# A change to a kernel

A Trainium2 kernel in raw Bass. Each change is traced through the code before it is run; then its result is given, and at the end why.

## The inputs

From the reference program:

~~~python
D_MODEL = 1024
BATCH = 1
SEQ = 512
DEPTH = 1
DEC_BATCH = 1
DEC_SEQ = 512
PAST_LEN = 128
MEM_LEN = 256
MLA_HEADS = 8
QK_NOPE_DIM = 64
QK_ROPE_DIM = 32
V_HEAD_DIM = 64
Q_LORA_RANK = 384
KV_LORA_RANK = 256
MLA_WIDTH = MLA_HEADS * V_HEAD_DIM
FNET_GROUPS = 4
FNET_GROUP_DIM = 128
FNET_WIDTH = FNET_GROUPS * FNET_GROUP_DIM
MIX_WIDTH = MLA_WIDTH + FNET_WIDTH
IN_WIDTH = Q_LORA_RANK + KV_LORA_RANK + QK_ROPE_DIM + FNET_WIDTH
XATTN_HEADS = 4
XATTN_HEAD_DIM = D_MODEL // XATTN_HEADS
D_FF = -(-8 * D_MODEL // (3 * 256)) * 256
ROPE_BASE = 10000.0
Q_BLOCK = 128
NORM_EPS = 1e-6
kernel_name = "hymba_mla_fnet_memory_encoder"
_drawn_inputs = setup_inputs
def setup_inputs(seed: int = 0) -> dict:
    key = jax.random.key(seed)
    ks = jax.random.split(key, 24)
    f32 = jnp.float32
    def w(k, shape, fan_in):
        return jax.random.normal(k, shape, f32) * (fan_in ** -0.5)
    def gain(k, shape):
        return 1.0 + 0.01 * jax.random.normal(k, shape, f32)
    L = DEPTH
    return {
        "x_prompt": jax.random.normal(ks[0], (BATCH, SEQ, D_MODEL), f32),
        "x_sample": jax.random.normal(ks[1], (DEC_BATCH, DEC_SEQ, D_MODEL), f32),
        "mem_prompt": jax.random.normal(ks[2], (BATCH, MEM_LEN, D_MODEL), f32),
        "mem_sample": jax.random.normal(ks[3], (DEC_BATCH, MEM_LEN, D_MODEL), f32),
        "ln_mix_g": gain(ks[4], (L, D_MODEL)),
        "w_in": w(ks[5], (L, D_MODEL, IN_WIDTH), D_MODEL),
        "q_norm_g": gain(ks[6], (L, Q_LORA_RANK)),
        "w_uq": w(ks[7], (L, Q_LORA_RANK, MLA_HEADS * (QK_NOPE_DIM + QK_ROPE_DIM)), Q_LORA_RANK),
        "kv_norm_g": gain(ks[8], (L, KV_LORA_RANK)),
        "w_ukv": w(ks[9], (L, KV_LORA_RANK, MLA_HEADS * (QK_NOPE_DIM + V_HEAD_DIM)), KV_LORA_RANK),
        "w_fnet": w(ks[10], (L, FNET_GROUPS, FNET_GROUP_DIM, FNET_GROUP_DIM), FNET_GROUP_DIM),
        "w_out": w(ks[11], (L, MIX_WIDTH, D_MODEL), MIX_WIDTH),
        "ln_x_g": gain(ks[12], (L, D_MODEL)),
        "mem_norm_g": gain(ks[13], (L, D_MODEL)),
        "w_xq": w(ks[14], (L, D_MODEL, D_MODEL), D_MODEL),
        "w_xkv": w(ks[15], (L, D_MODEL, 2 * D_MODEL), D_MODEL),
        "w_xo": w(ks[16], (L, D_MODEL, D_MODEL), D_MODEL),
        "ln_ffn_g": gain(ks[17], (L, D_MODEL)),
        "w_gate_up": w(ks[18], (L, D_MODEL, 2 * D_FF), D_MODEL),
        "w_down": w(ks[19], (L, D_FF, D_MODEL), D_FF),
        "final_norm_g": gain(ks[20], (D_MODEL,)),
    }
def setup_inputs(seed=0):
    import zlib
    import numpy as np
    out = dict(_drawn_inputs(seed))
    spreads = {}
    factors = {'ln_mix_g': 8.0,
     'q_norm_g': 8.0,
     'kv_norm_g': 8.0,
     'ln_x_g': 8.0,
     'mem_norm_g': 8.0,
     'ln_ffn_g': 8.0,
     'final_norm_g': 5.908}
    for name, (base, spread) in spreads.items():
        noise = np.random.default_rng([zlib.crc32(name.encode()), seed]).standard_normal(out[name].shape)
        drawn = base * np.exp(spread * noise) if base else spread * noise
        out[name] = __import__('jax').numpy.asarray(drawn.astype(out[name].dtype))
    for name, factor in factors.items():
        out[name] = (out[name] * factor).astype(out[name].dtype)
    return out
~~~

## The kernel

This version passes the check below. Parts that the changes do not touch are left out, as marked.

~~~python
from contextlib import ExitStack
import numpy as np
import concourse.bass as bass
from concourse import mybir
F32 = mybir.dt.float32
F32R = mybir.dt.float32r
ALU = mybir.AluOpType
ACT = mybir.ActivationFunctionType
AX = mybir.AxisListType
ds = bass.ds
P = 128
BANK = 512
BANKS = 8
RING = 6
EPS = 1e-6
class Count:
    def __init__(self, sem, per, bias=0):
        self.sem, self.per, self.bias = sem, per, bias
    def at(self, g, n):
        return self.bias + g * self.per + n
# ... lines 21 to 56 left out
def build(nc, x, x_t, mem, tables, ln_pair, ln_cols, w_in, q_norm_g, w_q, kv_norm_g, w_k, w_v, w_fnet, w_out, ln_x_g,
          mem_norm_g, w_xq, w_xkv, w_xo, w_gate_up, w_down, final_norm_g, y):
    G, S, D = x.shape
    M = mem.shape[1]
    QR, KR = w_q.shape[0], w_v.shape[0]
    FG, FD = w_fnet.shape[0], w_fnet.shape[1]
    FW = FG * FD
    ROPE = w_in.shape[1] - QR - KR - FW
    HALF = ROPE // 2
    HEADS = 8
    DV = w_v.shape[1] // HEADS
# ... lines 68 to 72 left out
    T = S // P
# ... lines 74 to 77 left out
    CQ, CK = QR // P, KR // P
    PAIRS = HEADS // 2
    FT = FF // P
    CHUNKS = FT // 2
    ROOT = 4
    assert (T, FG, DV, ROOT, KD) == (4, 4, 64, T, 8) and NOPE + 2 * ROPE == 2 * DV == P and FD == P and CHUNKS % 2 == 1
    OUT_ROWS = [(k + PAIRS) % KD for k in range(KD)]
    tiles, pass_end = [], {}
    W = {}
    TEN = {}
# ... lines 88 to 94 stand in the diff
             ("xk0", 4, (w_xkv, KD, 0, BANK)), ("n2t0", 2, None), ("xk1", 4, (w_xkv, KD, BANK, BANK)),
             ("n2t1", 2, None), ("xv0", MT, (w_xkv, KD, D, BANK)), ("n2t2", 2, None), ("n2t3", 2, None),
             ("xv1", MT, (w_xkv, KD, D + BANK, BANK)),
             ("xq0", 4, (w_xq, KD, 0, BANK)), ("xq1", 4, (w_xq, KD, BANK, BANK)),
             ("xo0", T, (w_xo, KD, 0, BANK)), ("xo1", T, (w_xo, KD, BANK, BANK))]
    tenancies = 0
    for name, count, product in order:
        TEN[name] = tenancies
        tenancies += count
# ... lines 104 to 115 left out
    FULL = ("Q0", "K0", "v0", "v1", "v2", "v3", "Q1", "Q2", "K1", "Q3", "Q4", "K2", "Q5", "Q6", "K3", "Q7")
    FREE = ("Q0", "K0", "v0", "v1", "v2", "v3", "Q1", "Q2", "Q3", "K1", "Q4", "Q5", "K2", "Q6", "Q7", "K3")
    for name, product in (("vv", "v3"), ("kA", "K1"), ("q0", "Q3"), ("kB", "K3"), ("q1", "Q7")):
# ... lines 119 to 140 left out
    with ctx:
        nc_base = (nc.sbuf_base + 63) // 64 * 64
        K = 1024
        def at(name, kb, shape, dt=F32):
            return nc.alloc_sbuf_tensor_at(name, shape, dt, offset=nc_base + int(kb * K))
        def sem(name):
            return ctx.enter_context(nc.semaphore(name))
# ... lines 148 to 151 left out
        ident = at("ident", 68, [P, P])
# ... lines 153 to 155 left out
        dft_hi = at("dft_hi", 70, [P, 2, 4, P], F32R)
        dft_lo = at("dft_lo", 74, [P, 2, 4, P], F32R)
        cw_hi = at("cw_hi", 78, [P, FG, 2, P], F32R)
        cw_lo = at("cw_lo", 82, [P, FG, 2, P], F32R)
        act_hi = at("act_hi", 86, [P, KD, S], F32R)
        act_lo = at("act_lo", 102, [P, KD, S], F32R)
        R = 118
        dft_raw = at("dft_raw", R + 77, [P, 2, 4, P])
        chan_raw = at("chan_raw", R + 81, [P, 2, P])
        fnet_raw = at("fnet_raw", R + 82, [P, FG, P])
# ... lines 166 to 171 left out
        u_t = at("u_t", R + 0, [P, FG, S])
        v_f = at("v_f", R + 8, [P, FG, S])
        v_hi = at("v_hi", R + 16, [P, FG, S], F32R)
        v_lo = at("v_lo", R + 24, [P, FG, S], F32R)
        f_hi = at("f_hi", R + 32, [P, FG, 4, 2, P], F32R)
# ... lines 177 to 196 stand in the diff
        pt_lo = at("pt_lo", R + 78, [P, 3, S], F32R)
        y_n = at("y_n", R + 84, [P, 2, S])
        max_diag = [act[:, PAIRS - 1, :].rearrange("p (t q) -> p t q", q=P) for act in (act_hi, act_lo)]
# ... lines 200 to 235 left out
        ps = ctx.enter_context(nc.psum_tensor("ps", [P, BANKS, BANK], F32))
# ... lines 237 to 250 left out
        psum_full = Count(sem("psum_full"), tenancies, 8)
        psum_free = Count(sem("psum_free"), tenancies, 1)
# ... lines 253 to 258 left out
        dft_ready = sem("dft_ready")
# ... lines 260 to 278 left out
        v_ready_f = Count(sem("v_ready_f"), FG)
        v_hi_done = Count(sem("v_hi_done"), FG)
        v_ready = Count(sem("v_ready"), FG)
        u_even = Count(sem("u_even"), FG)
        o1_copied = Count(sem("o1_copied"), FG)
# ... lines 284 to 289 stand in the diff
        minus_set = sem("minus_set")
        kr_full = Count(sem("kr_full"), 1)
        kr_hi = Count(sem("kr_hi"), 2)
# ... lines 293 to 299 left out
        k_lo = Count(sem("k_lo"), PAIRS)
# ... lines 301 to 307 left out
        y_recip = Count(sem("y_recip"), 2 * PAIRS)
        y_scaled = Count(sem("y_scaled"), PAIRS)
        y_hi = Count(sem("y_hi"), PAIRS)
        y_lo = Count(sem("y_lo"), PAIRS)
# ... lines 312 to 367 left out
        xo_full = Count(sem("xo_full"), 2 * XH)
        xo_hi = Count(sem("xo_hi"), 2 * XH)
        xo_free = Count(sem("xo_free"), 2 * XH)
# ... lines 371 to 377 stand in the diff
            n += count
        hi_done.per = n
        scale = float(DQ) ** -0.5
        xscale = float(XD) ** -0.5
        def wait_tile_used(eng, g, w):
            if w in pass_end:
                eng.wait_ge(psum_full.sem, psum_full.at(g, pass_end[w]))
# ... lines 385 to 423 left out
            n = WD_LOADS.index((j, c))
            return wd_in[n % WD_RING], n // WD_RING + 1
        def wd_tile(i, c):
# ... lines 427 to 432 stand in the diff
        Q_BANK, K_BANK = 0, 7
        A_BANK = 5
        B_BANK = (1, 2)
        Y_BANK = (3, 4)
        V_BANK = B_BANK + Y_BANK
        assert TEN["out0"] % BANKS == TEN["vv"] % BANKS == TEN["xq0"] % BANKS == TEN["xo0"] % BANKS == 5
        def full(g, name):
            return psum_full.sem, psum_full.at(g, TEN["vv"] + FULL.index(name) + 1)
        def free(g, name):
            return psum_free.sem, psum_free.at(g, TEN["vv"] + FREE.index(name) + 1)
        def half_rows(j):
            return slice(j * DV, (j + 1) * DV)
        CW_BANK = BANKS - 2
        ROW_BANK = CW_BANK - 1
        K1 = [0, 2, 1, 3]
        block = ctx.enter_context(nc.Block())
        @block.sync
        def _(sp):
# ... lines 451 to 460 left out
            for k in range(KD):
# ... lines 462 to 471 left out
                if k == 5:
                    sp.dma_start(ident[:], tables[:, 0:P]).then_inc(ident_in, 16)
# ... lines 474 to 481 left out
            for g in range(G):
                sp.wait_ge(psum_full.sem, psum_full.at(g, -2 * T + 1))
                sp.dma_start(c_gain[:, 0:QR], q_norm_g.partition_broadcast(P)).then_inc(cgain_in, 16)
                sp.dma_start(c_gain[:, QR:QR + KR], kv_norm_g.partition_broadcast(P)).then_inc(cgain_in, 16)
                for w in range(KD + 4 if g == 0 else 0, W["out0"] + 2 * RING):
                    load_tile(g, w)
                    if w == W["q1"]:
                        sp.wait_ge(psum_full.sem, psum_full.at(g, FA[FG - 1] + 2))
# ... lines 490 to 494 left out
                sp.wait_ge(y_lo.sem, y_lo.at(g, PAIRS))
# ... lines 496 to 510 left out
            sp.wait_ge(psum_full.sem, psum_full.at(G, -2 * T + 1))
# ... lines 512 to 548 left out
            sp.wait_ge(psum_free.sem, psum_free.at(G, 0))
# ... lines 550 to 604 left out
        def _(pool):
# ... lines 606 to 620 left out
            def odd_lo(g, c):
                pool.wait_ge(fodd_hi.sem, fodd_hi.at(g, c + 1))
                sub(f_lo[:, c, 2:4].rearrange("p k r c -> p (k r) c"), f_odd[:, c % 2],
                    f_hi[:, c, 2:4].rearrange("p k r c -> p (k r) c")).then_inc(f_ready.sem, 1)
            def rotate_key(g):
                pool.wait_ge(psum_free.sem, psum_free.at(g, TEN["z1"] + T))
                a, b = z[:, :, QR + KR:QR + KR + HALF], z[:, :, QR + KR + HALF:ZW]
                cos, sin = rope[:, 0], rope[:, 1]
                for i, (u, v) in enumerate(((a, cos), (b, sin), (b, cos), (a, sin))):
                    nc.gpsimd.tensor_tensor(k_rot[:, i], u, v, ALU.mult).then_inc(krot.sem, 1)
                pool.wait_ge(krot.sem, krot.at(g, 4))
                for i in range(4):
                    nc.gpsimd.tensor_tensor(k_st[:, :, i, 0:HALF], k_rot[:, 0], k_rot[:, 1],
                                            ALU.subtract).then_inc(krot.sem, 1)
                    nc.gpsimd.tensor_tensor(k_st[:, :, i, HALF:ROPE], k_rot[:, 2], k_rot[:, 3],
                                            ALU.add).then_inc(krot.sem, 1)
# ... lines 637 to 639 left out
            def prob_lo(g, n):
                pool.wait_ge(p_hi.sem, p_hi.at(g, n + 1))
                sub(pt_lo[:, n % 3, :], prob[:, n % 2, :], pt_hi[:, n % 3, :]).then_inc(p_lo.sem, 1)
# ... lines 643 to 645 left out
            for g in range(G):
                weights_lo(g, "u")
                for i in range(2):
                    weights_lo(g, f"z{i}", 0, 4)
                    if g == 0 and i == 0:
                        pool.wait_ge(const_mid, 1)
                        sub(dft_lo[:], dft_raw[:], dft_hi[:]).then_inc(dft_ready, 1)
                    odd_lo(g, 2 * i)
# ... lines 654 to 663 stand in the diff
                for h in range(HEADS):
                    for b in range(T):
                        if b == 0 and h + 1 < HEADS:
# ... lines 667 to 673 left out
                pair_lo(g, PAIRS - 1)
# ... lines 675 to 680 left out
            for f in range(KD):
                p, k = ("P1", "P2")[f // 4], f % 4
                pool.wait_ge(psum_free.sem, psum_free.at(G, NORM3 + f + 1))
# ... lines 684 to 735 left out
        def _(act):
            def copy(out, in_):
                return nc.scalar.activation(out, in_, ACT.Copy)
            act.wait_ge(eps_set, 1)
            nc.scalar.activation(stats[:, 27:28], eps, ACT.Sqrt)
            def weight_hi(g, w):
# ... lines 742 to 744 left out
                copy(w_hi[:, s, 0:n], w_raw[:, s, 0:n]).then_inc(w_hi_done.sem, 1)
# ... lines 746 to 759 left out
            def hi_out(g, ten, out, in_):
                act.wait_ge(psum_full.sem, psum_full.at(g, ten + 1))
                copy(out, in_).then_inc(hi_done.sem, 1)
            def bank(ten, n=BANK):
                return ps[:, ten % BANKS, 0:n]
# ... lines 765 to 771 left out
            def key_rope_hi(g):
                act.wait_ge(kr_full.sem, kr_full.at(g, 1))
                for j in range(2):
                    copy(kt_hi[half_rows(1 - j), j, :], ps[half_rows(1 - j), A_BANK, :]).then_inc(kr_hi.sem, 1)
            def query_hi(g, h):
# ... lines 777 to 779 left out
                copy(qt_hi[:, h % 2, :], q_f[:]).then_inc(q_hi.sem, 1)
            def key_hi(g, h):
# ... lines 782 to 785 left out
                copy(kt_hi[o, h % 2, :], ps[o, K_BANK, :]).then_inc(k_hi.sem, 1)
            def value_hi(g, t):
                act.wait_ge(*full(g, f"v{t}"))
                copy(v_hi_st[:, t, :, 0:3:2, :],
                     ps[:, V_BANK[t], :].rearrange("p (q j d) -> p q j d", j=2, d=DV)).then_inc(hi_done.sem, 1)
            def prob_out(g, n):
# ... lines 792 to 799 left out
                copy(pt_hi[:, n % 3, :], prob[:, n % 2, :]).then_inc(p_hi.sem, 1)
            def sums_out(g, h):
# ... lines 802 to 804 left out
                copy(y_n[half_rows(h % 2), h // 2 % 2, :], ps[half_rows(1 - h % 2), Y_BANK[h % 2], :]).then_inc(y_sums.sem, 1)
            def pair_hi(g, p):
                act.wait_ge(y_scaled.sem, y_scaled.at(g, p + 1))
                copy(act_hi[:, p, :], y_n[:, p % 2, :]).then_inc(y_hi.sem, 1)
# ... lines 809 to 829 left out
            for g in range(G):
                weights_hi(g, "u", KD - RING if g == 0 else 0, KD - 1)
                act.wait_ge(row_full, g + 1)
                copy(rstd_row[:], ps[:, ROW_BANK, :]).then_inc(row_copied, 1)
                weights_hi(g, "u", KD - 1, KD)
                if g == 0:
                    act.wait_ge(cw_full, 2)
                    for a in range(2):
                        copy(cw_hi[:, :, a, :], ps[:, CW_BANK + a, :].rearrange("p (g d) -> p g d", g=FG)
                             ).then_inc(cw_hi_done, 1)
                    act.wait_ge(const_in, 2 * 16)
                    copy(dft_hi[:], dft_raw[:]).then_inc(const_mid, 1)
                for c in range(FG):
                    act.wait_ge(v_ready_f.sem, v_ready_f.at(g, c + 1))
                    copy(v_hi[:, c, :], v_f[:, c, :]).then_inc(v_hi_done.sem, 1)
                    weights_hi(g, "z0", c, c + 1)
                def fourier_in(c):
                    ten = FA[c]
                    hi_out(g, ten, f_hi[:, c, 0:2].rearrange("p k r c -> p (k r c)"), bank(ten))
                    act.wait_ge(psum_free.sem, psum_free.at(g, ten + 2))
                    copy(f_hi[:, c, 2:4].rearrange("p k r c -> p (k r) c"), f_odd[:, c % 2]).then_inc(fodd_hi.sem, 1)
                def fourier_out(c):
                    ten = FB[c]
                    hi_out(g, ten, act_hi[:, 4 + c, :].rearrange("p (n k) -> p k n", k=ROOT),
                           tile4(ten))
                for i in range(2):
                    if i == 1:
                        act.wait_ge(psum_free.sem, psum_free.at(g, TEN["z0"] + T))
                        for t in range(T):
                            weights_hi(g, "z1", t, t + 1)
                            square(g, t, z[:, t, 0:QR], c_junk[:, 0:QR], T + t, QR)
                        root(g, T, T, T)
                    fourier_in(2 * i)
# ... lines 863 to 876 stand in the diff
                key_hi(g, 1)
                act.wait_ge(v_filled.sem, v_filled.at(g, 2))
                for t in range(T):
# ... lines 880 to 897 left out
                pair_hi(g, PAIRS - 1)
# ... lines 899 to 908 left out
                act.wait_ge(psum_free.sem, psum_free.at(g, TEN["out1"] + T))
# ... lines 910 to 936 left out
                def x_prob_t(h):
                    for b in range(MT):
                        act.wait_ge(xp_full.sem, xp_full.at(g, MT * h + b + 1))
                        copy(xpt_hi[:, h % 2, b, :], ps[:, XT_BANK[b], :]).then_inc(xp_hi.sem, 1)
                def x_out(h):
                    for d in range(2):
                        act.wait_ge(xo_full.sem, xo_full.at(g, 2 * h + d + 1))
                        copy(act_hi[:, 2 * h + d, :], ps[:, XO_BANK[d], :]).then_inc(xo_hi.sem, 1)
# ... lines 945 to 968 left out
            def first_hi(f):
                p, k = ("P1", "P2")[f // 4], f % 4
                act.wait_ge(psum_full.sem, psum_full.at(G, NORM3 + f + 1))
                copy(h_hi[p][:, k, :], ps[:, NORM3 + f, :]).then_inc(hi_done.sem, 1)
            for f in range(4):
                first_hi(f)
            act.wait_ge(psum_free.sem, psum_free.at(G, 0))
# ... lines 976 to 980 left out
            def p1_copy(q):
# ... lines 982 to 984 left out
                copy(p1[:, q % AHEAD, :], ps[:, bank_x(q), :]).then_inc(p1_copied, 1)
            def visit_hi(n):
# ... lines 987 to 995 left out
                copy(slot_tile(w_hi, n), visit_source(n)).then_inc(w_hi_done.sem, 1)
# ... lines 997 to 1008 left out
            def t_round(p, k, src):
                copy(h_hi[p][:, k, :], src).then_inc(t_hi, 1)
            act.wait_ge(spilled[1], 16 * T)
            for k in range(4):
                act.wait_ge(b1_full, k + 1)
                copy(hf[:, 2, k, :], ps[:, B12_BANK[k], :]).then_inc(b1_copied, 1)
# ... lines 1015 to 1036 left out
            def down_hi(w):
# ... lines 1038 to 1041 left out
                copy(w_hi[:, n % RING, :], a_raw[:, w % 4, :]).then_inc(w_hi_done.sem, 1)
# ... lines 1043 to 1049 left out
                copy(w_hi[:, (n + 1) % RING, :], wd_tile(i, c)).then_inc(w_hi_done.sem, 1)
# ... lines 1051 to 1077 left out
            for w in range(NW2):
                i, c = divmod(w, CHUNKS)
                if c == CHUNKS - 1 and DOWN[i] == "P1":
                    for t in range(T):
                        act.wait_ge(tile_full, T * i + t + 1)
                        copy(p1_t[:, t, :], ps[:, t, :]).then_inc(p1_out, 1)
# ... lines 1084 to 1116 left out
        def _(dve):
            dve.sem_inc(psum_free.sem, psum_free.bias)
# ... lines 1119 to 1122 left out
            def bank(ten, n=BANK):
                return ps[:, ten % BANKS, 0:n]
            def tile4(ten):
                return bank(ten).rearrange("p (a b) -> p a b", b=P)
            def lo_out(g, n, ten, out, in_, hi):
                dve.wait_ge(hi_done.sem, hi_done.at(g, n + 1))
                sub(out, in_, hi).then_inc(psum_free.sem, 1)
# ... lines 1130 to 1149 left out
            def key_rope_lo(g, j):
                dve.wait_ge(kr_hi.sem, kr_hi.at(g, 2))
                o = half_rows(1 - j)
                sub(kt_lo[o, j, :], ps[o, A_BANK, :], kt_hi[o, j, :]).then_inc(kr_lo.sem, 1)
            def query_out(g, h):
# ... lines 1155 to 1157 left out
                nc.vector.tensor_tensor(q_f[:], ps[:, Q_BANK, :], turn[:, h % 2, :], ALU.mult).then_inc(psum_free.sem, 1)
            def key_lo(g, h):
                dve.wait_ge(k_hi.sem, k_hi.at(g, max(h + 1, 2)))
                o = half_rows(h % 2)
                sub(kt_lo[o, h % 2, :], ps[o, K_BANK, :],
                    kt_hi[o, h % 2, :]).then_inc(k_lo.sem if h % 2 == 0 else psum_free.sem, 1)
            def value_lo(g, t):
                dve.wait_ge(hi_done.sem, hi_done.at(g, HI["vv"] + t + 1))
                sub(v_lo_st[:, t, :, 0:3:2, :], ps[:, V_BANK[t], :].rearrange("p (q j d) -> p q j d", j=2, d=DV),
                    v_hi_st[:, t, :, 0:3:2, :]).then_inc(psum_free.sem, 1)
# ... lines 1168 to 1206 left out
            def add_to_x(g, name, half):
                for t in range(T):
                    ten = TEN[name] + t
                    dve.wait_ge(psum_full.sem, psum_full.at(g, ten + 1))
                    o = x_res[:, g * T + t, half * BANK:(half + 1) * BANK]
                    nc.vector.tensor_tensor(o, bank(ten), o, ALU.add).then_inc(psum_free.sem, 1)
            for g in range(G):
                def norm_x(g, t, dst, gain, ten_used):
                    if ten_used is not None:
                        dve.wait_ge(psum_full.sem, psum_full.at(g, ten_used))
                    normed(dst, x_res[:, g * T + t, :], t, gain).then_inc(h_ready.sem, 1)
                dve.wait_ge(row_copied, g + 1)
                for c in range(FG):
                    ten = TEN["u"] + c
                    dve.wait_ge(psum_full.sem, psum_full.at(g, ten + 1))
                    nc.vector.tensor_tensor(u_t[:, c, :], bank(ten), rstd_row[:], ALU.mult).then_inc(psum_free.sem, 1)
                dve.wait_ge(psum_free.sem, psum_free.at(g, TEN["u"] + FG))
# ... lines 1224 to 1232 left out
                def fourier_in(c):
                    ten = FA[c]
                    o = (slice(None), c, slice(0, 2))
                    dve.wait_ge(hi_done.sem, hi_done.at(g, HI["chan01"] + c + 1))
                    sub(f_lo[o].rearrange("p k r c -> p (k r c)"), bank(ten),
                        f_hi[o].rearrange("p k r c -> p (k r c)")).then_inc(psum_free.sem, 1)
                    dve.wait_ge(psum_full.sem, psum_full.at(g, ten + 2))
                    if c >= 2:
                        dve.wait_ge(f_ready.sem, f_ready.at(g, c - 1))
# ... lines 1242 to 1247 left out
                    nc.vector.tensor_tensor(fo[:, 3, :], cs[:, 1, :], o1[:, 0, :],
                                            ALU.subtract).then_inc(psum_free.sem, 1)
                def fourier_out(c):
                    ten = FB[c]
                    n = HI["positions"] + c
                    lo_out(g, n, ten, act_lo[:, 4 + c, :].rearrange("p (n k) -> p k n", k=ROOT), tile4(ten),
                           act_hi[:, 4 + c, :].rearrange("p (n k) -> p k n", k=ROOT))
                for i in range(2):
                    fourier_in(2 * i)
                    fourier_in(2 * i + 1)
                    if i == 1:
                        dve.wait_ge(cgain_in, (g + 1) * 32)
                        invert(g, 0, T, T)
                        for t in range(T):
                            a = z[:, t, 0:QR]
                            normed(a, a, T + t, c_gain[:, 0:QR]).then_inc(c_normed.sem, 1)
                    for t in range(T):
                        ten = TEN[f"z{i}"] + t
                        dve.wait_ge(psum_full.sem, psum_full.at(g, ten + 1))
                        if g == 0 and i == 0 and t == 0:
                            dve.wait_ge(dft_ready, 1)
# ... lines 1269 to 1284 stand in the diff
                key_rope_lo(g, 1)
                key_lo(g, 0)
                head_max(g, 0, 0)
# ... lines 1288 to 1556 left out
            def add_out(i, row, col, bank, done):
# ... lines 1558 to 1560 left out
                nc.vector.tensor_tensor(o, ps[:, bank + t, :], o, ALU.add).then_inc(done, 1)
# ... lines 1562 to 1599 left out
        def _(pe):
            pe.sem_inc(psum_full.sem, psum_full.bias)
            def three(out, s_hi, s_lo, m_hi, m_lo, start, stop, more=False):
                nc.tensor.matmul(out, s_hi, m_hi, start=start, stop=False, skip_group_check=more)
                nc.tensor.matmul(out, s_hi, m_lo, start=False, stop=False, skip_group_check=more)
                return nc.tensor.matmul(out, s_lo, m_hi, start=False, stop=stop, skip_group_check=more)
            def bank(ten, n=BANK):
                return ps[:, ten % BANKS, 0:n]
            def claim(g, ten):
                pe.wait_ge(psum_free.sem, psum_free.at(g, max(ten - BANKS + 1, 0)))
            def by_tokens(g, name, s_hi, s_lo, count, rows=None, before=None, steps=None):
                nk, n = next((p[1], p[3]) for m, _, p in order if m == name)
                for k in steps or range(nk):
# ... lines 1613 to 1617 left out
                    for t in range(count):
# ... lines 1619 to 1624 left out
                        if k == nk - 1:
                            last.then_inc(psum_full.sem, 1)
                    if k < nk - 1:
                        last.then_inc(w_used.sem, 1)
            def by_features(g, name, m_hi, m_lo, n, first=False, before=None):
                for k in range(KD):
# ... lines 1631 to 1653 left out
                    for f in range(4):
                        if k == 0 and first and g > 0:
                            pe.wait_ge(psum_free.sem, psum_free.at(g, f - 4))
                        if k == 0 and not first:
                            claim(g, TEN[name] + f)
                        o = slice(f * P, (f + 1) * P)
                        last = three(bank(TEN[name] + f, n), w_hi[:, s, o], w_lo[:, s, o], m_hi[:, k, 0:n],
                                     m_lo[:, k, 0:n], k == 0, k == KD - 1)
                        if k == KD - 1:
                            last.then_inc(psum_full.sem, 1)
                    if k < KD - 1:
                        last.then_inc(w_used.sem, 1)
            def transpose_tokens(g, ten0, h_count, src):
                pe.wait_ge(h_ready.sem, h_ready.at(g, h_count))
                for j in range(2):
                    claim(g, ten0 + j)
                    for i in range(4):
                        o = slice((4 * j + i) * P, (4 * j + i + 1) * P)
                        last = nc.tensor.transpose(ps[:, (ten0 + j) % BANKS, i * P:(i + 1) * P], src[:, o], ident[:])
                    last.then_inc(psum_full.sem, 1)
            def transpose_features(g, ten0, h_count, src):
                pe.wait_ge(h_ready.sem, h_ready.at(g, h_count))
                for f in range(KD):
                    claim(g, ten0 + f)
                    for t in range(T):
                        last = nc.tensor.transpose(ps[:, (ten0 + f) % BANKS, t * P:(t + 1) * P],
                                                   src[:, t, f * P:(f + 1) * P], ident[:])
# ... lines 1681 to 1687 stand in the diff
                last.then_inc(kr_full.sem, 1)
            def query(g, h, k):
                w = W["q0" if h < PAIRS else "q1"] + k
                pe.wait_ge(w_ready.sem, w_ready.at(g, w + 1))
# ... lines 1692 to 1698 stand in the diff
                if k == CQ - 1:
                    last.then_inc(psum_full.sem, 1)
                elif h % PAIRS == PAIRS - 1:
                    last.then_inc(w_used.sem, 1)
            def key_pair(g, p):
# ... lines 1704 to 1710 stand in the diff
                    o = slice((2 * k + p % 2) * P, (2 * k + p % 2 + 1) * P)
                    last = three(ps[:, K_BANK, :], w_hi[:, w % RING, o], w_lo[:, w % RING, o], c_hi[:, CQ + k, :],
                                 c_lo[:, CQ + k, :], k == 0, k == CK - 1)
                last.then_inc(psum_full.sem, 1)
# ... lines 1715 to 1720 stand in the diff
                if k == CK - 1:
                    last.then_inc(psum_full.sem, 1)
                elif t == T - 1:
                    last.then_inc(w_used.sem, 1)
            def row_maxima(g, h, half):
                pe.wait_ge(q_hi.sem, q_hi.at(g, h + 1))
# ... lines 1727 to 1733 stand in the diff
                    t = 2 * half + i
                    last = nc.tensor.matmul(ps[:, A_BANK + i, :], qt_hi[:, h % 2, t * P:(t + 1) * P], kt_hi[:, h % 2, :],
                                            start=True, stop=True)
                last.then_inc(a_full.sem, 1)
            def scores(g, h, b):
# ... lines 1739 to 1752 left out
                nc.tensor.matmul(out, kt_hi[:, j, o], qt_hi[:, j, :], start=True, stop=False)
                nc.tensor.matmul(out, kt_hi[:, j, o], qt_lo[:, j, :], start=False, stop=False)
                nc.tensor.matmul(out, kt_lo[:, j, o], qt_hi[:, j, :], start=False, stop=False)
                nc.tensor.matmul(out, minus_ones[:], max_diag[j].rearrange("p t q -> p (t q)"),
                                 start=False, stop=True).then_inc(b_full.sem, 1)
            def weighted(g, n):
# ... lines 1759 to 1767 left out
                v_lo_h = v_lo_st[:, b, h // 2, o, :].rearrange("p a d -> p (a d)")
                three(ps[:, Y_BANK[h % 2], :], v_hi_h, v_lo_h, pt_hi[:, n % 3, :], pt_lo[:, n % 3, :],
                      b == 0, b == T - 1).then_inc(v_done.sem, 1)
            for g in range(G):
                def row_of_rstd():
                    pe.wait_ge(ident_in, 16)
                    pe.wait_ge(rstds.sem, rstds.at(g, 0))
                    claim(g, ROW_BANK)
                    for t in range(T):
                        last = nc.tensor.matmul(ps[:, ROW_BANK, t * P:(t + 1) * P],
                                                rstd[:, t:t + 1].broadcast_to([P, P]), ident[:], start=True, stop=True)
                    last.then_inc(row_full, 1)
                by_features(g, "u", act_hi, act_lo, S, first=True, before={KD - 1: row_of_rstd})
# ... lines 1781 to 1786 left out
                def fourier_channels(c):
                    pe.wait_ge(const_ready, 2)
                    pe.wait_ge(v_ready.sem, v_ready.at(g, c + 1))
                    for b in range(2):
                        ten = FA[c] + b
                        claim(g, ten)
                        for i in range(2):
                            o = slice((2 * b + i) * P, (2 * b + i + 1) * P)
                            last = three(ps[:, ten % BANKS, i * 2 * P:(i + 1) * 2 * P], v_hi[:, c, o], v_lo[:, c, o],
# ... lines 1796 to 1827 stand in the diff
                        pe.wait_ge(psum_free.sem, psum_free.at(g, TEN["out0"]))
                    if k >= PAIRS:
# ... lines 1830 to 1835 stand in the diff
                values(g, 0, 0)
                values(g, 0, 1)
                row_maxima(g, 0, 0)
# ... lines 1839 to 1844 left out
                for k in range(CQ):
                    query(g, 1, k)
                pe.wait_ge(minus_set, 1)
                for h in range(HEADS):
                    for b in range(T):
                        n = T * h + b
                        scores(g, h, b)
                        if b < CQ and h + 2 < HEADS:
# ... lines 1853 to 1870 left out
                pe.wait_ge(psum_free.sem, psum_free.at(g, TEN["mem"] + 2 * MT))
# ... lines 1872 to 1878 left out
                pe.wait_ge(psum_free.sem, psum_free.at(g, TEN["n2t3"] + 2))
# ... lines 1880 to 1891 left out
                def x_prob_t(h):
                    pe.wait_ge(xprob_ready.sem, xprob_ready.at(g, T * h + T))
                    for b in range(MT):
                        if h == 0:
                            pe.wait_ge(psum_free.sem, psum_free.at(g, TEN["xq1"] + b + 1))
# ... lines 1897 to 1912 left out
                def first_scores():
                    pe.wait_ge(psum_free.sem, psum_free.at(g, TEN["xq0"] + 4))
# ... lines 1915 to 1931 left out
            def product(v):
# ... lines 1933 to 1936 left out
                if p == "P1":
                    if q < AHEAD:
                        pe.wait_ge(psum_free.sem, psum_free.at(G, NORM3 + bank_x(q) + 1))
# ... lines 1940 to 1959 left out
                for k in range(4):
                    if q == 0:
                        if p in ("P1", "P2"):
                            pe.wait_ge(psum_free.sem, psum_free.at(G, NORM3 + (k if p == "P1" else 4 + k) + 1))
# ... lines 1964 to 1977 left out
            for k in range(4):
                pe.wait_ge(psum_free.sem, psum_free.at(G, NORM3 + B12_BANK[k] + 1))
# ... lines 1980 to 1989 left out
            def down_tile(i, c, t):
# ... lines 1991 to 1993 left out
                first = T if p in ("P3", "P7", "P4") else 0
# ... lines 1995 to 2050 left out
    G, S, D = arrays["x"].shape
# ... lines 2052 to 2072 left out
~~~

## The check

Each version is built for the chip and then run in the instruction-level simulator with its race detector on. The run must end, and the outputs must be finite and agree with the reference within bounds. A version can fail by a data race, a semaphore race, a deadlock, NaN or inf, wrong values, a read of memory that it has not written, or a refusal by the build. The simulator fills memory that was never written with NaN and refuses most reads of bytes that still belong to an earlier tile.

## Change 1, to the kernel above

~~~diff
--- before.py
+++ after.py
@@ -88,7 +88,7 @@
     order = [("u", 4, (w_in, KD, ZW, BANK)),
              ("chan01", 4, None), ("z0", T, (w_in, KD, 0, QR)),
              ("chan23", 4, None), ("z1", T, (w_in, KD, QR, ZW - QR)),
-             ("positions", FG, None), ("c", CQ + CK, None),
+             ("cq", CQ, None), ("ck", CK, None), ("positions", FG, None),
              ("vv", 16, (w_v, CK, 0, BANK)), ("kA", 0, (w_k, 1, 0, BANK)), ("q0", 0, (w_q, CQ, 0, BANK)),
              ("kB", 0, (w_k, 1, 0, BANK)), ("q1", 0, (w_q, CQ, BANK, BANK)),
              ("out0", T, (w_out, KD, 0, BANK)), ("mem", 2 * MT, None), ("out1", T, (w_out, KD, BANK, BANK)),
@@ -177,20 +177,21 @@
         f_lo = at("f_lo", R + 48, [P, FG, 4, 2, P], F32R)
         f_odd = at("f_odd", R + 64, [P, 2, 4, P])
         o1 = at("o1", R + 68, [P, 2, P])
+        y_f = at("y_f", R + 64, [P, ROOT, FG * P])
         z = at("z", R + 76, [P, T, ZW])
         c_gain = at("c_gain", R + 86.5, [P, QR + KR])
-        c_hi = at("c_hi", R + 44, [P, CQ + CK, S], F32R)
-        c_lo = at("c_lo", R + 54, [P, CQ + CK, S], F32R)
+        c_hi = at("c_hi", R + 6, [P, CQ + CK, S], F32R)
+        c_lo = at("c_lo", R + 16, [P, CQ + CK, S], F32R)
         k_rot = at("k_rot", R + 72, [P, 4, T, HALF])
         k_st = at("k_st", R + 30, [P, T, 4, ROPE])
         turn = at("turn", R + 0, [P, 2, S])
         q_f = at("q_f", R + 4, [P, S])
-        v_hi_st = at("v_hi_st", R + 6, [P, T, PAIRS, 3, DV], F32R)
-        v_lo_st = at("v_lo_st", R + 18, [P, T, PAIRS, 3, DV], F32R)
+        v_hi_st = at("v_hi_st", R + 32, [P, T, PAIRS, 3, DV], F32R)
+        v_lo_st = at("v_lo_st", R + 44, [P, T, PAIRS, 3, DV], F32R)
         y_raw = at("y_raw", R + 30, [P, S])
-        kt_hi = at("kt_hi", R + 32, [P, 2, S], F32R)
-        kt_lo = at("kt_lo", R + 36, [P, 2, S], F32R)
-        prob = at("prob", R + 40, [P, 2, S])
+        kt_hi = at("kt_hi", R + 26, [P, 2, S], F32R)
+        kt_lo = at("kt_lo", R + 56, [P, 2, S], F32R)
+        prob = at("prob", R + 60, [P, 2, S])
         qt_hi = at("qt_hi", R + 64, [P, 2, S], F32R)
         qt_lo = at("qt_lo", R + 68, [P, 2, S], F32R)
         pt_hi = at("pt_hi", R + 72, [P, 3, S], F32R)
@@ -284,6 +285,8 @@
         fodd_hi = Count(sem("fodd_hi"), FG)
         f_ready = Count(sem("f_ready"), FG)
         c_normed = Count(sem("c_normed"), 2 * T)
+        fy_full = Count(sem("fy_full"), ROOT)
+        fy_copied = Count(sem("fy_copied"), ROOT)
         krot = Count(sem("krot"), 12)
         v_filled = Count(sem("v_filled"), 2)
         turn_in = sem("turn_in")
@@ -371,7 +374,7 @@
         out_sent = sem("out_sent")
         HI = {}
         n = 0
-        for name, count in (("chan01", 2), ("chan23", 2), ("positions", FG), ("c", CQ + CK),
+        for name, count in (("chan01", 2), ("chan23", 2), ("cq", CQ), ("ck", CK), ("positions", FG),
                             ("vv", T), ("mem", 2 * MT), ("xk0", 4), ("n2t0", 2), ("xk1", 4), ("n2t1", 2), ("xv0", MT),
                             ("n2t2", 2), ("n2t3", 2), ("xv1", MT), ("xq0", 4), ("xq1", 4)):
             HI[name] = n
@@ -427,6 +430,7 @@
             return wd[:, {"P1": 0, "P7": 0, "P2": 1, "P4": 1, "P3": 2, "P6": 2, "P5": 3}[DOWN[i]] * CHUNKS + c, :]
         FA = [TEN["chan01"], TEN["chan01"] + 2, TEN["chan23"], TEN["chan23"] + 2]
         FB = [TEN["positions"] + c for c in range(FG)]
+        FY_BANK = [(TEN["z1"] + k) % BANKS for k in range(ROOT)]
         XS_BANK = [(TEN["xo0"] + i) % BANKS for i in range(4)]
         XT_BANK = [(TEN["xo0"] + i) % BANKS for i in (4, 5)]
         XO_BANK = [(TEN["xo0"] + i) % BANKS for i in (6, 7)]
@@ -654,10 +658,10 @@
                     weights_lo(g, f"z{i}", 4, 6)
                     odd_lo(g, 2 * i + 1)
                     weights_lo(g, f"z{i}", 6, 8)
-                pool.wait_ge(psum_full.sem, psum_full.at(g, FA[FG - 1] + 2))
+                rotate_key(g)
+                pool.wait_ge(fy_full.sem, fy_full.at(g, ROOT))
                 nc.gpsimd.memset(v_hi_st[:, :, :, 1, :].bitcast(F32), 1.0).then_inc(v_filled.sem, 1)
                 nc.gpsimd.memset(v_lo_st[:, :, :, 1, :].bitcast(F32), 0.0).then_inc(v_filled.sem, 1)
-                rotate_key(g)
                 query_lo(g, 0)
                 EARLY_LO = {(0, 1): ("vv", 0), (0, 3): ("vv", 1), (1, 0): ("kA", 0), (1, 1): ("q0", 0), (1, 3): ("q0", 1),
                             (2, 1): ("q0", 2), (5, 0): ("kB", 0), (6, 3): ("q1", 0), (7, 1): ("q1", 1), (7, 3): ("q1", 2)}
@@ -863,14 +867,19 @@
                     weights_hi(g, f"z{i}", 4, 6)
                     fourier_in(2 * i + 1)
                     weights_hi(g, f"z{i}", 6, 8)
+                for f in range(CQ):
+                    hi_out(g, TEN["cq"] + f, c_hi[:, f, :], bank(TEN["cq"] + f))
                 act.wait_ge(psum_free.sem, psum_free.at(g, TEN["z1"] + T))
                 for t in range(T):
                     square(g, T + t, z[:, t, QR:QR + KR], c_junk[:, 0:KR], t, KR)
                 root(g, 2 * T, 0, T)
+                for k in range(ROOT):
+                    act.wait_ge(fy_full.sem, fy_full.at(g, k + 1))
+                    copy(y_f[:, k, :], ps[:, FY_BANK[k], :]).then_inc(fy_copied.sem, 1)
+                for f in range(CK):
+                    hi_out(g, TEN["ck"] + f, c_hi[:, CQ + f, :], bank(TEN["ck"] + f))
                 for c in range(FG):
                     fourier_out(c)
-                for f in range(CQ + CK):
-                    hi_out(g, TEN["c"] + f, c_hi[:, f, :], bank(TEN["c"] + f))
                 key_rope_hi(g)
                 query_hi(g, 0)
                 key_hi(g, 0)
@@ -1269,16 +1278,16 @@
                         n = Z_COLS[i].stop - Z_COLS[i].start
                         nc.vector.tensor_scalar(z[:, t, Z_COLS[i]], bank(ten, n), rstd[:, t:t + 1], None,
                                                 ALU.mult).then_inc(psum_free.sem, 1)
+                for f in range(CQ):
+                    lo_out(g, HI["cq"] + f, TEN["cq"] + f, c_lo[:, f, :], bank(TEN["cq"] + f), c_hi[:, f, :])
                 invert(g, 1, T)
                 for t in range(T):
                     a = z[:, t, QR:QR + KR]
                     normed(a, a, t, c_gain[:, QR:QR + KR]).then_inc(c_normed.sem, 1)
-                fourier_out(0)
-                fourier_out(1)
-                fourier_out(2)
-                fourier_out(3)
-                for f in range(CQ + CK):
-                    lo_out(g, HI["c"] + f, TEN["c"] + f, c_lo[:, f, :], bank(TEN["c"] + f), c_hi[:, f, :])
+                for f in range(CK):
+                    lo_out(g, HI["ck"] + f, TEN["ck"] + f, c_lo[:, CQ + f, :], bank(TEN["ck"] + f), c_hi[:, CQ + f, :])
+                for c in range(FG):
+                    fourier_out(c)
                 dve.wait_ge(turn_in, 16 * (g + 1))
                 query_out(g, 0)
                 key_rope_lo(g, 0)
@@ -1681,7 +1690,7 @@
                     last.then_inc(psum_full.sem, 1)
             def key_rope(g):
                 pe.wait_ge(krot.sem, krot.at(g, 12))
-                pe.wait_ge(psum_free.sem, psum_free.at(g, FB[1] + 1))
+                pe.wait_ge(psum_free.sem, psum_free.at(g, TEN["cq"] + 2))
                 for t in range(T):
                     last = nc.tensor.transpose(ps[:, A_BANK, t * P:(t + 1) * P],
                                                k_st[:, t].rearrange("p a d -> p (a d)"), ident[:])
@@ -1692,7 +1701,7 @@
                 if k == 0 and h > 0:
                     pe.wait_ge(*free(g, f"Q{h - 1}"))
                 if h == 0:
-                    pe.wait_ge(psum_free.sem, psum_free.at(g, TEN["c"] + k + 1))
+                    pe.wait_ge(psum_free.sem, psum_free.at(g, TEN["ck"] + CK if k == 0 else TEN["cq"] + k + 1))
                 o = slice(h % PAIRS * P, (h % PAIRS + 1) * P)
                 last = three(ps[:, Q_BANK, :], w_hi[:, w % RING, o], w_lo[:, w % RING, o], c_hi[:, k, :], c_lo[:, k, :],
                              k == 0, k == CQ - 1)
@@ -1704,7 +1713,7 @@
                 w = W["kA" if p < 2 else "kB"]
                 pe.wait_ge(w_ready.sem, w_ready.at(g, w + 1))
                 if p == 0:
-                    pe.wait_ge(psum_free.sem, psum_free.at(g, TEN["c"] + CQ + CK))
+                    pe.wait_ge(psum_free.sem, psum_free.at(g, TEN["ck"] + CK))
                 else:
                     pe.wait_ge(*free(g, f"K{p - 1}"))
                 for k in range(CK):
@@ -1715,6 +1724,8 @@
             def values(g, k, t):
                 w = W["vv"] + k
                 pe.wait_ge(w_ready.sem, w_ready.at(g, w + 1))
+                if k == 0:
+                    pe.wait_ge(psum_free.sem, psum_free.at(g, FB[t] + 1))
                 o = slice(t * P, (t + 1) * P)
                 last = three(ps[:, V_BANK[t], :], c_hi[:, CQ + k, o], c_lo[:, CQ + k, o], w_hi[:, w % RING, :],
                              w_lo[:, w % RING, :], k == 0, k == CK - 1)
@@ -1727,7 +1738,7 @@
                 pe.wait_ge(k_hi.sem, k_hi.at(g, h + 1))
                 if h == 0 and half == 0:
                     pe.wait_ge(kr_lo.sem, kr_lo.at(g, 2))
-                    pe.wait_ge(psum_free.sem, psum_free.at(g, FB[2] + 1))
+                    pe.wait_ge(psum_free.sem, psum_free.at(g, TEN["cq"] + 3))
                 if h > 0 or half > 0:
                     pe.wait_ge(a_max.sem, a_max.at(g, 2 * h + half))
                 for i in range(2):
@@ -1796,32 +1807,40 @@
                                          cw_hi[:, c].rearrange("p a d -> p (a d)"),
                                          cw_lo[:, c].rearrange("p a d -> p (a d)"), True, True)
                         last.then_inc(psum_full.sem, 1)
+                def fourier_class(k):
+                    pe.wait_ge(psum_free.sem, psum_free.at(g, TEN["z1"] + k + 1))
+                    out = ps[:, FY_BANK[k], :].rearrange("p (c d) -> p c d", c=FG)
+                    for a in range(2):
+                        last = three(out, dft_hi[:, a, k, :], dft_lo[:, a, k, :], f_hi[:, :, k, a, :], f_lo[:, :, k, a, :],
+                                     a == 0, a == 1)
+                    last.then_inc(fy_full.sem, 1)
                 def fourier_positions(c):
-                    pe.wait_ge(dft_ready, 1)
-                    pe.wait_ge(f_ready.sem, f_ready.at(g, c + 1))
-                    ten = FB[c]
-                    claim(g, ten)
-                    pe.wait_ge(psum_free.sem, psum_free.at(g, FA[c] + 1))
+                    claim(g, FB[c])
                     for k in range(ROOT):
-                        for a in range(2):
-                            last = three(ps[:, ten % BANKS, K1[k] * P:(K1[k] + 1) * P], f_hi[:, c, k, a, :],
-                                         f_lo[:, c, k, a, :], dft_hi[:, a, k, :], dft_lo[:, a, k, :],
-                                         a == 0, a == 1)
+                        last = nc.tensor.transpose(ps[:, FB[c] % BANKS, K1[k] * P:(K1[k] + 1) * P],
+                                                   y_f[:, k, c * P:(c + 1) * P], ident[:])
+                    last.then_inc(psum_full.sem, 1)
+                def latent(name, first, f):
+                    claim(g, TEN[name] + f)
+                    for t in range(T):
+                        last = nc.tensor.transpose(ps[:, (TEN[name] + f) % BANKS, t * P:(t + 1) * P],
+                                                   z[:, t, (first + f) * P:(first + f + 1) * P], ident[:])
                     last.then_inc(psum_full.sem, 1)
                 by_tokens(g, "z0", act_hi, act_lo, T, before={**({1: channel_weights} if g == 0 else {}),
                                                               4: lambda: fourier_channels(0),
                                                               6: lambda: fourier_channels(1)})
                 by_tokens(g, "z1", act_hi, act_lo, T, before={3: lambda: fourier_channels(2),
                                                               5: lambda: fourier_channels(3)})
-                for c in range(FG):
-                    fourier_positions(c)
+                pe.wait_ge(c_normed.sem, c_normed.at(g, T))
+                for f in range(CQ):
+                    latent("cq", 0, f)
+                pe.wait_ge(dft_ready, 1)
+                pe.wait_ge(f_ready.sem, f_ready.at(g, FG))
+                for k in range(ROOT):
+                    fourier_class(k)
                 pe.wait_ge(c_normed.sem, c_normed.at(g, 2 * T))
-                for f in range(CQ + CK):
-                    claim(g, TEN["c"] + f)
-                    for t in range(T):
-                        last = nc.tensor.transpose(ps[:, (TEN["c"] + f) % BANKS, t * P:(t + 1) * P],
-                                                   z[:, t, f * P:(f + 1) * P], ident[:])
-                    last.then_inc(psum_full.sem, 1)
+                for f in range(CK):
+                    latent("ck", CQ, f)
                 def out0(k):
                     if k == 0:
                         pe.wait_ge(a_max.sem, a_max.at(g, 2 * HEADS))
@@ -1830,6 +1849,9 @@
                         pe.wait_ge(y_lo.sem, y_lo.at(g, k - PAIRS + 1))
                     by_tokens(g, "out0", act_hi, act_lo, T, OUT_ROWS, steps=(k,))
                 key_rope(g)
+                pe.wait_ge(fy_copied.sem, fy_copied.at(g, ROOT))
+                for c in range(FG):
+                    fourier_positions(c)
                 for k in range(CQ):
                     query(g, 0, k)
                 key_pair(g, 0)
~~~

### Trace

1. Hunks in order.
- `order`: `positions`, `c` become `cq` (3), `ck` (2), `positions` (4).
- SBUF: new `y_f` at R+64; `c_hi`, `c_lo`, `v_hi_st`, `v_lo_st`, `kt_hi`, `kt_lo`, `prob` move.
- Semaphores: `fy_full`, `fy_copied`, four increments each per pass.
- `HI`: same reorder.
- `FY_BANK` from `TEN["z1"]`.
- Pool: `rotate_key` moves ahead of the memsets, which now wait on `fy_full`.
- ACT: cq halves, squares, root, four copies to `y_f`, ck halves, `fourier_out`.
- DVE: cq low halves, norm, ck low halves, `fourier_out`.
- PE: new waits in `key_rope`, `query`, `key_pair`, `values`, `row_maxima`; `fourier_class`, transposing `fourier_positions`, and `latent` replace the old loops.

2. Tenancies and banks. u is 0-3, chan01 4-7, z0 8-11, chan23 12-15, z1 16-19, cq 20-22, ck 23-24, positions 25-28, vv 29. The assertion `TEN["vv"] % BANKS == 5` holds, since 29 % 8 = 5. Banks: cq 4, 5, 6; ck 7, 0; positions 1, 2, 3, 4. `FY_BANK` is 16..19 mod 8, so 0, 1, 2, 3. Both ck[1] and class 0 use bank 0.

3. Counter order. PE increments `psum_full` in the order z1, cq, ck, positions, then Q0. DVE frees z1, cq, ck, positions in the same order. ACT's `hi_done` order is chan23, cq, ck, positions, then vv, and `HI` lists the same. The counts agree.

4. SBUF, cq halves. Does `c_hi` (R+6 to 16) overwrite live data in `u_t`, `v_f`? `c_lo` (R+16 to 26) covers `v_hi` and part of `v_lo`. The cq transposes follow z1 on PE, and z1 holds every `fourier_channels`, the last after `v_ready` for c=3. The Trainium skill's TensorE page says matmuls start and complete in program order, so `hi_out`'s wait on `psum_full` covers the PE reads of `v_hi` and `v_lo`. The lines that read `u_t` and `v_f` for the odd parts are left out; they feed `v_ready`.

5. SBUF, `y_f`. Its size is 4*512*4 = 8 KiB, R+64 to 72, over `f_odd` (64-68) and `o1` (68-69). ACT writes it after `fy_full` 1, which follows PE's `f_ready.at(g, FG)`, counted by Pool's `odd_lo` reads of `f_odd`; DVE filled `f_odd` from `o1` before that. Later `qt_hi` and `qt_lo` take the same bytes, behind Q0, whose matmuls follow the `y_f` transposes on PE. Both ends are covered.

6. SBUF, the V tiles. `v_hi_st` is R+32 to 44 and `v_lo_st` R+44 to 56, over `f_hi` and `f_lo`. The memsets follow `pool.wait_ge(fy_full.sem, fy_full.at(g, ROOT))`, after the last matmul that reads those tiles. `kt_lo` 56-60 and `prob` 60-64 are written later still. `kt_hi` 26-30 meets `v_lo`, which is finished.

7. `rotate_key` lost the wait on FA[3]+2. It writes `k_st` at R+30 to 32, over the end of `v_lo`. Its own wait, `psum_free` z1+T, means that z1's last matmuls finished, and `fourier_channels(3)` precedes z1 step 5. That wait closes it.

8. Later bank takeovers. `key_rope` writes bank 5 after cq+2, so tenancy 21 is freed. `row_maxima` writes 5 and 6 after cq+3. `query` bank 0 and `key_pair` bank 7 wait for ck+CK. `values` t waits for FB[t]+1, banks 1 to 4. Positions in banks 1 to 3 come after `fy_copied.at(g, ROOT)`, and bank 4 after its claim on tenancy 20.

9. Class writes. `fourier_class(k)` waits for z1[k] to be freed, then fills bank k with 4*128 = 512 columns in six matmuls, starting with a == 0. Each tile fits one 2 KiB bank, and the transposes of `y_f` use the F32 `ident`, as the z transposes do.

10. Can the ck transposes overwrite a class result that has not been copied? PE runs classes 0 to 3, then `pe.wait_ge(c_normed.sem, c_normed.at(g, 2 * T))`, then `latent("ck", CQ, 0)` into bank 7 and `latent("ck", CQ, 1)` into bank 24 % 8 = 0. The second one's claim waits for `psum_free.at(g, 24 - 8 + 1)`, that is 17: z1[0] freed. This was already required before class 0 wrote, so it protects nothing of class 0.

11. Does `c_normed` 2T order it? DVE makes those increments after `invert(g, 1, T)`, which depends on ACT's squares and `root(g, 2 * T, 0, T)`. On ACT, `copy(y_f[:, k, :], ps[:, FY_BANK[k], :])` comes after `root`. DVE can therefore normalise and release PE while ACT is still at, or before, the copy of bank 0. PE's only `pe.wait_ge(fy_copied.sem, ...)` stands after `key_rope(g)`, past both ck transposes. `hi_out` for ck orders ACT after PE, the wrong direction.

12. Consequence. PE's write of four transposes into bank 0 and ACT's read of class 0 from bank 0 have no ordering between them in any pass g. They touch the same bytes and the same quadrants. The Trainium skill's PSUM page makes a TensorE write beside a ScalarE read of one bank and quadrant a collision, and the read could also pick up latent data. ck[0] in bank 7 is clear, and classes 1 to 3 stay in banks 1 to 3 until the `fy_copied` wait.

13. Could a cycle block first? cq needs `c_normed` T, which DVE gives before evacuating z1. ACT's cq halves need only the cq transposes; DVE's cq low halves need `hi_done`; root needs z1 freed; the class copies need `f_ready`, from Pool, before its `fy_full` wait. Pool reaches `rotate_key` with z1 freed. No cycle appears.

14. Weighing. Layout, counters and other banks close. The unordered pair on bank 0, between ck[1]'s transposes and ACT's copy of class 0, exists on every schedule as a missing order, whether or not values suffer. The forecast is a data race reported in the first pass.

Verdict before the run: it fails with a data race (chance of passing: 5 in 100).

### Result

The version failed with a data race.

~~~text
PsumBankConflict: PSUM bank conflict (core 0): PE WRITE(ps) and the earlier Activation READ(ps) both use PSUM bank 0, partitions 0-31, and nothing orders them: the earlier instruction is Activation instruction #74 and engine PE is only synchronized with Activation instructions through #73.
Prior Instruction I-2649 : ACT Activation wait:S[fy_full]>=1 out=[dt.float32@y_f_80_set:[[2048, 128], [1, 512]]] in=[dt.float32@ps_set:[[4096, 128], [1, 512]], 0, 1, 0] func=ActivationFunctionType.Copy  update:S[fy_copied]++1
Current Instruction I-7992 :  PE Matmult wait:S[psum_free]>=18 out=[dt.float32@ps_set:[[4096, 128], [1, 128]]] in=[dt.float32@ident_53_set:[[128, 128], [1, 128]], dt.float32@z_81_set+512:[[2688, 128], [1, 128]]] start_tensor_calc=True stop_tensor_calc=True is_transpose=True tile_size=(128, 128) tile_position=(0, 0) 
~~~

## Trying a fix

Steps 10 to 12 found this fault. I-7992 is `latent("ck", CQ, 1)`: its wait for 18 is the claim's 17 plus bias 1. I-2649, Activation #74, copies class 0 from bank 0. The PE needs `fy_copied` 1 before the ck transposes.

~~~diff
--- before.py
+++ after.py
@@ -1840,4 +1840,5 @@
                     fourier_class(k)
                 pe.wait_ge(c_normed.sem, c_normed.at(g, 2 * T))
+                pe.wait_ge(fy_copied.sem, fy_copied.at(g, 1))
                 for f in range(CK):
                     latent("ck", CQ, f)
~~~

The added wait orders the ck transpose into bank 0 behind the ACT copy of class 0. No cycle appears: that copy needs only `root` and `fy_full` 1, both reachable before ck, and the ck halves follow it on ACT. Classes 1 to 3 keep their wait for all four copies. The chief remaining risk is a hidden alias of the moved SBUF tiles in left-out lines. Chance of passing: 85 in 100.

The patched version passed the check.

The run confirms that the patched order passes the check; it was not run on a chip. The patch cures the race but adds more order than needed. The cause's "before the ck transposes" is too wide: tenancy 23 is in bank 7 and only tenancy 24 is in bank 0. The patch gives up any overlap of the first with the copy of class 0. The rest of the change stays, and the printed code shows no other place to mend.

## Why change 1 failed

The deciding rule is the message's bank conflict. The Trainium skill's PSUM page states the same hazard: a TensorE write beside a ScalarE read of one bank and quadrant is not arbitrated and raises an error. Before the change the position results and the `c` transposes were counted tenants released through `psum_free`, so `claim` sufficed between them. A chip is exposed too; whether its timing overlaps them is not run.

The trace in hindsight. The forecast was right. Steps 10 and 11 decided it, and both hold. One clause of step 4 is false: `z1` holds only `fourier_channels` 2 and 3, while 0 and 1 stand in `z0`; `z0` precedes `z1` on PE, so the order argued there still holds. Step 11 rests on an inference for `invert(g, 1, T)`, whose waits are left out; the message's #73 and #74 agree with it. Step 4 leaves the readers of `u_t` and `v_f` unseen. The patched version's pass settles that doubt, and steps 5 to 8 and 13, for the checker only.

To carry over. When a result is put in a PSUM bank outside the tenancy counter that guards the banks, check every later `claim` on that bank: it waits only for the previous counted tenant, so unless another wait or engine order already puts the uncounted result's last reader first, it needs a separate wait on that reader.
